# Hybrid layer: gated linear attention, multiscale pooling, MLP and final norm

A Trainium2 kernel in Tile, and a series of changes to it. Each change is traced through the code, then its result is given.

The kernel streams `wts` in 2048-column chunks through `raw`, splits each into an F32R `hi` part and a residual `lo`, and accumulates three products per tile in PSUM slots of tag `acc`. Key, value, query, gate, pooling, output and MLP strips follow one another in a fixed order on TensorE, while ScalarE and VectorE split weights and evacuate results. Small steps such as `rms1_end`, `gates`, `back`, `output` and `gla_T` wait in the Python list `side`; `ws_strip` pops four of them per call and `as_chunk` pops two, so the list order fixes the program order. The pool `gq` lives until `gstack.close()`, after which `lp` and `zt` reuse its bytes. Semaphores and slot waits are generated from the tile accesses in program order, with four slots each for tags "m", "tmp", "acc" and "gp".

## The reference

~~~python
import jax, jax.numpy as jnp
from jax import lax
import numpy as np
D_MODEL = 2048
BATCH = 1
SEQ = 256
DEPTH = 1
N_META = 16
CHUNK = 64
MIX_WIDTH = D_MODEL
GLA_WIDTH = MIX_WIDTH // 2
POOL_WIDTH = MIX_WIDTH - GLA_WIDTH
GLA_HEADS = 4
GLA_DV = GLA_WIDTH // GLA_HEADS
GLA_DK = GLA_DV // 2
GLA_KW = GLA_HEADS * GLA_DK
GATE_RANK = 16
GATE_TAU = 16.0
POOL_WINDOWS = (2, 4, 8, 16)
POOL_GROUPS = len(POOL_WINDOWS)
POOL_GC = POOL_WIDTH // POOL_GROUPS
D_FF = 4 * D_MODEL
EPS = 1e-6
SPLIT_POINTS = (
    GLA_KW,
    2 * GLA_KW,
    2 * GLA_KW + GLA_WIDTH,
    2 * GLA_KW + 2 * GLA_WIDTH,
    2 * GLA_KW + 2 * GLA_WIDTH + GATE_RANK,
)
D_IN = 2 * GLA_KW + 2 * GLA_WIDTH + GATE_RANK + POOL_WIDTH
kernel_name = "hybrid_gla_multiscale_pool_meta"
def rmsnorm(x, w):
    xf = x.astype(jnp.float32)
    y = xf * lax.rsqrt(jnp.mean(xf * xf, axis=-1, keepdims=True) + EPS)
    return (y * w.astype(jnp.float32)).astype(x.dtype)
def gla_chunked(q, k, v, logg):
    B, T, H, DK = q.shape
    DV = v.shape[-1]
    N = T // CHUNK
    def chunks(a):
        return a.reshape(B, N, CHUNK, H, a.shape[-1]).transpose(0, 3, 1, 2, 4)
    q, k, v, logg = chunks(q), chunks(k), chunks(v), chunks(logg)
    G = jnp.cumsum(logg, axis=3)
    G_last = G[:, :, :, -1:, :]
    q_dec = q * jnp.exp(G)
    k_inv = k * jnp.exp(-G)
    causal = jnp.tril(jnp.ones((CHUNK, CHUNK), dtype=bool))
    scores = jnp.einsum('bhncd,bhnsd->bhncs', q_dec, k_inv)
    scores = jnp.where(causal, scores, 0.0)
    o_intra = jnp.einsum('bhncs,bhnsv->bhncv', scores, v)
    k_to_end = k * jnp.exp(G_last - G)
    dS = jnp.einsum('bhncd,bhncv->bhndv', k_to_end, v)
    decay = jnp.exp(G_last[:, :, :, 0, :])
    def step(S, inp):
        dec, ds = inp
        return dec[..., None] * S + ds, S
    S0 = jnp.zeros((B, H, DK, DV), jnp.float32)
    _, S_prev = lax.scan(step, S0, (decay.transpose(2, 0, 1, 3), dS.transpose(2, 0, 1, 3, 4)))
    S_prev = S_prev.transpose(1, 2, 0, 3, 4)
    o_inter = jnp.einsum('bhncd,bhndv->bhncv', q_dec, S_prev)
    o = o_intra + o_inter
    return o.transpose(0, 2, 3, 1, 4).reshape(B, T, H, DV)
def multiscale_pool(pu, pool_w, pool_scale):
    B, L, _ = pu.shape
    xg = pu.astype(jnp.float32).reshape(B, L, POOL_GROUPS, POOL_GC)
    cs = jnp.pad(jnp.cumsum(xg, axis=1), ((0, 0), (1, 0), (0, 0), (0, 0)))
    t = jnp.arange(L)
    win = jnp.array(POOL_WINDOWS, dtype=jnp.int32)
    lo = jnp.maximum(t[:, None] + 1 - win[None, :], 0)
    g_idx = jnp.arange(POOL_GROUPS)[None, :]
    window_sum = cs[:, 1:] - cs[:, lo, g_idx]
    count = (t[:, None] + 1 - lo).astype(jnp.float32)[None, :, :, None]
    y = window_sum / count - xg
    y = jnp.einsum('blgc,gcd->blgd', y, pool_w.astype(jnp.float32))
    return y.reshape(B, L, POOL_WIDTH) * pool_scale.astype(jnp.float32)
def hybrid_layer(h, norm1_w, w_in, gate_w2, gate_b, gla_norm_w, pool_w, pool_scale,
                 w_out, norm2_w, mlp_w1, mlp_w2):
    B, L, _ = h.shape
    u = rmsnorm(h, norm1_w)
    proj = u @ w_in
    q, k, v, r, glr, pu = jnp.split(proj, SPLIT_POINTS, axis=-1)
    g_raw = (glr @ gate_w2 + gate_b).astype(jnp.float32)
    logg = jax.nn.log_sigmoid(g_raw) / GATE_TAU
    pad = (-N_META) % CHUNK
    def heads(a, d):
        a = a.astype(jnp.float32).reshape(B, L, GLA_HEADS, d)
        return jnp.pad(a, ((0, 0), (pad, 0), (0, 0), (0, 0)))
    o = gla_chunked(heads(q, GLA_DK) * (GLA_DK ** -0.5), heads(k, GLA_DK),
                    heads(v, GLA_DV), heads(logg, GLA_DK))[:, pad:]
    o = rmsnorm(o, gla_norm_w)
    gate_out = jax.nn.silu(r.astype(jnp.float32)).reshape(B, L, GLA_HEADS, GLA_DV)
    o_gla = (o * gate_out).reshape(B, L, GLA_WIDTH)
    o_pool = multiscale_pool(pu, pool_w, pool_scale)
    mixed = jnp.concatenate([o_gla, o_pool], axis=-1).astype(h.dtype)
    h = h + mixed @ w_out
    z = rmsnorm(h, norm2_w) @ mlp_w1
    h = h + jnp.square(jax.nn.relu(z)) @ mlp_w2
    return h
def setup_inputs(seed: int = 0) -> dict:
    key = jax.random.key(seed)
    ks = jax.random.split(key, 16)
    f32 = jnp.float32
    nrm = lambda k, shape, s: jax.random.normal(k, shape, f32) * s
    return {
        "x": nrm(ks[0], (BATCH, SEQ, D_MODEL), 1.0),
        "meta_tokens": nrm(ks[1], (N_META, D_MODEL), 1.0),
        "norm1_w": 1.0 + nrm(ks[2], (DEPTH, D_MODEL), 0.02),
        "w_in": nrm(ks[3], (DEPTH, D_MODEL, D_IN), D_MODEL ** -0.5),
        "gate_w2": nrm(ks[4], (DEPTH, GATE_RANK, GLA_KW), GATE_RANK ** -0.5),
        "gate_b": nrm(ks[5], (DEPTH, GLA_KW), 0.1),
        "gla_norm_w": 1.0 + nrm(ks[6], (DEPTH, GLA_DV), 0.02),
        "pool_w": nrm(ks[7], (DEPTH, POOL_GROUPS, POOL_GC, POOL_GC), POOL_GC ** -0.5),
        "pool_scale": 1.0 + nrm(ks[8], (DEPTH, POOL_WIDTH), 0.1),
        "w_out": nrm(ks[9], (DEPTH, MIX_WIDTH, D_MODEL), MIX_WIDTH ** -0.5),
        "norm2_w": 1.0 + nrm(ks[10], (DEPTH, D_MODEL), 0.02),
        "mlp_w1": nrm(ks[11], (DEPTH, D_MODEL, D_FF), D_MODEL ** -0.5),
        "mlp_w2": nrm(ks[12], (DEPTH, D_FF, D_MODEL), D_FF ** -0.5),
        "final_norm_w": 1.0 + nrm(ks[13], (D_MODEL,), 0.02),
    }
def reference(x, meta_tokens, norm1_w, w_in, gate_w2, gate_b, gla_norm_w, pool_w,
              pool_scale, w_out, norm2_w, mlp_w1, mlp_w2, final_norm_w):
    B = x.shape[0]
    meta = jnp.broadcast_to(meta_tokens[None].astype(x.dtype), (B, N_META, D_MODEL))
    h = jnp.concatenate([meta, x], axis=1)
    for i in range(DEPTH):
        h = hybrid_layer(h, norm1_w[i], w_in[i], gate_w2[i], gate_b[i], gla_norm_w[i],
                         pool_w[i], pool_scale[i], w_out[i], norm2_w[i], mlp_w1[i], mlp_w2[i])
    h = rmsnorm(h, final_norm_w)
    return h[:, N_META:]
_drawn_inputs = setup_inputs
def setup_inputs(seed=0):
    import zlib
    import numpy as np
    out = dict(_drawn_inputs(seed))
    spreads = {}
    factors = {'norm1_w': 3.012,
     'gate_b': 3.486,
     'gla_norm_w': 20.308,
     'norm2_w': 10.806,
     'final_norm_w': 21.343,
     'pool_scale': 3.202}
    for name, (base, spread) in spreads.items():
        noise = np.random.default_rng([zlib.crc32(name.encode()), seed]).standard_normal(out[name].shape)
        drawn = base * np.exp(spread * noise) if base else spread * noise
        out[name] = __import__('jax').numpy.asarray(drawn.astype(out[name].dtype))
    for name, factor in factors.items():
        out[name] = (out[name] * factor).astype(out[name].dtype)
    return out
~~~

## The kernel

This version passes the check below.

~~~python
from contextlib import ExitStack
import concourse.bass as bass
import concourse.tile as tile
from concourse import mybir
from concourse._compat import with_exitstack
F32 = mybir.dt.float32
F32R = mybir.dt.float32r
I32 = mybir.dt.int32
AF = mybir.ActivationFunctionType
ALU = mybir.AluOpType
PSUM = bass.MemoryType.PSUM
P = 128
D = 2048
KD = D // P
S = 256
NT = S // P
META = 16
L = META + S
H = 4
DK = 128
DV = 256
RANK = 16
FF = 4 * D
GROUPS = 8
EPS = 1e-6
MAGIC = 0x5F3759DF
C_TRI, C_AFH, C_AFT, C_AFM, C_ID, C_ONE, C_MASK = 0, 128, 192, 320, 336, 464, 592
N_TRI, N_CONST = 336, 720
@with_exitstack
def hybrid_gla_pool_kernel(
    ctx: ExitStack,
    tc: tile.TileContext,
    wts: bass.AP,
    xT: bass.AP,
    x: bass.AP,
    meta: bass.AP,
    w_glr: bass.AP,
    gate_w2: bass.AP,
    rows: bass.AP,
    cols: bass.AP,
    pool_w: bass.AP,
    const: bass.AP,
    out: bass.AP,
):
    nc = tc.nc
    act, dve, pe = nc.scalar, nc.vector, nc.tensor
    cp = ctx.enter_context(tc.tile_pool(name="cp", bufs=1))
    big = ctx.enter_context(tc.tile_pool(name="big", bufs=1))
    mp = ctx.enter_context(tc.tile_pool(name="mp", bufs=4))
    rawp = ctx.enter_context(tc.tile_pool(name="rawp", bufs=3))
    hip = ctx.enter_context(tc.tile_pool(name="hip", bufs=4))
    lop = ctx.enter_context(tc.tile_pool(name="lop", bufs=4))
    accp = ctx.enter_context(tc.tile_pool(name="accp", bufs=4, space=PSUM))
    gpp = ctx.enter_context(tc.tile_pool(name="gpp", bufs=4, space=PSUM))
    gt = ctx.enter_context(tc.tile_pool(name="gt", bufs=4))
    gstack = ctx.enter_context(ExitStack())
    gq = gstack.enter_context(tc.tile_pool(name="gq", bufs=1))
    def acc():
        return accp.tile([P, 512], F32, tag="acc", name="acc")
    def gp():
        return gpp.tile([P, 512], F32, tag="gp", name="gp")
    def split(raw, hi, lo):
        act.copy(out=hi, in_=raw)
        dve.tensor_tensor(out=lo, in0=raw, in1=hi.bitcast(F32), op=ALU.subtract)
    side = []
    def idle():
        pass
    def run_side(n=1):
        for _ in range(min(n, len(side))):
            side.pop(0)()
    def raw_chunk(ci, parts=1):
        raw = rawp.tile([P, 2048], F32, tag="raw", name="raw")
        n = 2048 // parts
        for i in range(parts):
            nc.sync.dma_start(out=raw[:, i * n : (i + 1) * n], in_=wts[ci, :, i * n : (i + 1) * n])
        return raw
    def halves(raw):
        res = []
        for hf in range(2):
            hi = hip.tile([P, 1024], F32R, tag="hi", name="hi")
            lo = lop.tile([P, 1024], F32R, tag="lo", name="lo")
            split(raw[:, hf * 1024 : (hf + 1) * 1024], hi, lo)
            res.append((hi, lo))
        return res
    cst = cp.tile([P, N_CONST], F32, name="cst")
    ident = cst[:, C_ID : C_ID + P]
    col = cp.tile([P, 24], F32, name="col")
    n2, psc = col[:, 0:16], col[:, 16:24]
    one = cp.tile([P, 1], F32, name="one")
    dve.memset(one, 1.0)
    warm = cp.tile([P, 512], mybir.dt.bfloat16, name="warm")
    dve.memset(warm, 1.0)
    ps = gp()
    for _ in range(9):
        pe.matmul(ps, warm[:, :P], warm, start=True, stop=True)
    warm = cp.tile([P, 1], F32, name="warm1")
    act.activation(warm, one, AF.Exp)
    u_hi = big.tile([P, KD, L], F32R, tag="u_hi", name="u_hi")
    u_lo = big.tile([P, KD, L], F32R, tag="u_lo", name="u_lo")
    def load_x(k0, n):
        st = mp.tile([P, 4, L + 1], F32, tag="m", name="xTs")
        nc.sync.dma_start(out=st[:, :n], in_=xT[:, k0 : k0 + n, :])
        return st
    def make_u(k, st):
        w = st[:, L : L + 1]
        act.activation(u_hi[:, k, :], st[:, :L], AF.Copy, scale=w)
        dve.scalar_tensor_tensor(
            out=u_lo[:, k, :], in0=st[:, :L], scalar=w,
            in1=u_hi[:, k, :].bitcast(F32), op0=ALU.mult, op1=ALU.subtract,
        )
    early = gq.tile([P, 768], F32, tag="gw0", name="early")
    glr_raw, gb = early[:, 512:], early[:, :512]
    g2 = gq.tile([48, 512], F32, tag="gw1", name="g2")
    gnw = gq.tile([P, DV], F32, name="gnw")
    def rsqrt(dst, ssq, n, parts, w):
        v = cp.tile([P, w], F32, tag="rs_v", name="rs_v", bufs=2)[:parts]
        a = cp.tile([P, w], F32, tag="rs_a", name="rs_a", bufs=2)[:parts]
        dve.tensor_scalar(out=v, in0=ssq, scalar1=1.0 / n, scalar2=EPS, op0=ALU.mult, op1=ALU.add)
        dve.tensor_scalar(
            out=dst.bitcast(I32), in0=v.bitcast(I32), scalar1=-0.5, scalar2=float(MAGIC),
            op0=ALU.mult, op1=ALU.add,
        )
        for _ in range(3):
            dve.tensor_tensor(out=a, in0=v, in1=dst, op=ALU.mult)
            dve.scalar_tensor_tensor(out=a, in0=a, scalar=-0.5, in1=dst, op0=ALU.mult, op1=ALU.mult)
            dve.scalar_tensor_tensor(out=dst, in0=a, scalar=1.5, in1=dst, op0=ALU.add, op1=ALU.mult)
    ssq1 = cp.tile([P, 3], F32, name="ssq1")
    dve.memset(ssq1, 1.0)
    rstd = cp.tile([P, 3], F32, name="rstd")
    rbc = cp.tile([P, L], F32, name="rbc")
    def rms1():
        for t in range(3):
            n = P if t < 2 else META
            xn = mp.tile([P, D], F32, tag="m", name="xn")
            nc.sync.dma_start(out=xn[:n], in_=x[:, t, :] if t < 2 else meta)
            act.activation(xn[:n], xn[:n], AF.Square, accum_out=ssq1[:n, t : t + 1])
    def rms1_end():
        rsqrt(rstd, ssq1, D, P, 3)
    def rms1_rows():
        ps = gp()
        for t in range(3):
            n = P if t < 2 else META
            o = META + t * P if t < 2 else 0
            dg = gt.tile([P, P], F32, tag="sm", name="dg")
            dve.tensor_scalar(
                out=dg[:n, :n], in0=ident[:n, :n], scalar1=rstd[:n, t : t + 1], scalar2=None, op0=ALU.mult
            )
            pe.matmul(ps[:, o : o + n], cst[:n, C_ONE : C_ONE + P], dg[:n, :n], start=True, stop=True)
        dve.tensor_copy(out=rbc, in_=ps[:, :L])
    def ws_strip(raws, lo_t, side=None):
        n = L - lo_t
        ps = [acc(), acc()]
        for c, raw in enumerate(raws):
            if callable(raw):
                raw = raw()
            for hf, (hi, lo) in enumerate(halves(raw)):
                for j in range(4):
                    k = c * 8 + hf * 4 + j
                    for m in range(2):
                        o = ps[m][:, :n]
                        cs = slice(j * 256 + m * P, j * 256 + (m + 1) * P)
                        pe.matmul(o, hi[:, cs], u_hi[:, k, lo_t:L], start=k == 0, stop=False)
                        pe.matmul(o, hi[:, cs], u_lo[:, k, lo_t:L], start=False, stop=False)
                        pe.matmul(o, lo[:, cs], u_hi[:, k, lo_t:L], start=False, stop=k == KD - 1)
                run_side()
        return [p[:, :n] for p in ps]
    def as_chunk(ps, ci, a_hi, a_lo, off, ks, k0, first, last):
        hs = halves(raw_chunk(ci))
        for j in range(4):
            hi, lo = hs[j // 2]
            cs = slice((j % 2) * 512, (j % 2 + 1) * 512)
            k = k0 + j
            for t in range(NT):
                ts = slice(off + t * P, off + (t + 1) * P)
                st, sp = first and j == 0, last and j == 3
                pe.matmul(ps[t], a_hi[:, k, ts], hi[:, cs], start=st, stop=False)
                pe.matmul(ps[t], a_hi[:, k, ts], lo[:, cs], start=False, stop=False)
                pe.matmul(ps[t], a_lo[:, k, ts], hi[:, cs], start=False, stop=sp)
            if j % 2:
                run_side()
    kp = [acc() for _ in range(H)]
    for c in range(4):
        raw = rawp.tile([P, 2048], F32, tag="raw", name="raw")
        xs = {}
        if c == 0:
            steps = ((0, 1), (1, 1), (2, 2))
        else:
            steps = ((0, 4),)
        for o, n in steps:
            st = load_x(4 * c + o, n)
            for j in range(n):
                xs[o + j] = st[:, j]
            nc.sync.dma_start(
                out=raw[:, o * 512 : (o + n) * 512], in_=wts[c, :, o * 512 : (o + n) * 512]
            )
        w = []
        for hf in range(2):
            hi = hip.tile([P, 1024], F32R, tag="hi", name="hi")
            lo = lop.tile([P, 1024], F32R, tag="lo", name="lo")
            for j in (2 * hf, 2 * hf + 1):
                make_u(4 * c + j, xs[j])
                cs = slice((j % 2) * 512, (j % 2 + 1) * 512)
                split(raw[:, j * 512 : (j + 1) * 512], hi[:, cs], lo[:, cs])
            w.append((hi, lo))
        for jj in ((0,), (1,), (2, 3)) if c == 0 else ((0, 1), (2, 3)) if c < 3 else ((0, 1, 2, 3),):
            for m in range(H):
                for j in jj:
                    k = 4 * c + j
                    hi, lo = w[j // 2]
                    o = kp[m][:, :L]
                    cs = slice((j % 2) * 512 + m * P, (j % 2) * 512 + (m + 1) * P)
                    pe.matmul(o, hi[:, cs], u_hi[:, k, :], start=k == 0, stop=False)
                    pe.matmul(o, hi[:, cs], u_lo[:, k, :], start=False, stop=False)
                    pe.matmul(o, lo[:, cs], u_hi[:, k, :], start=False, stop=k == KD - 1)
    ci = 4
    nc.sync.dma_start(out=glr_raw, in_=w_glr)
    nc.sync.dma_start(out=cst, in_=const)
    nc.sync.dma_start(out=col, in_=cols)
    nc.sync.dma_start(out=g2, in_=gate_w2)
    nc.sync.dma_start(out=gb, in_=rows[:, 0:512].partition_broadcast(P))
    nc.sync.dma_start(out=gnw, in_=rows[:, 512:768].partition_broadcast(P))
    kT = [gq.tile([P, L], F32, name=f"kT{h}") for h in range(H)]
    for m in range(H):
        if m % 2:
            dve.tensor_copy(out=kT[m], in_=kp[m][:, :L])
        else:
            act.copy(out=kT[m], in_=kp[m][:, :L])
    def norm_k():
        for m in range(H):
            dve.tensor_tensor(out=kT[m], in0=kT[m], in1=rbc, op=ALU.mult)
    def norm_k_late():
        rms1_rows()
        norm_k()
    cr = gq.tile([P, N_TRI], F32R, name="cr")
    act.copy(out=cr, in_=cst[:, :N_TRI])
    side += [rms1, idle, idle, rms1_end, idle, norm_k_late]
    def ws_next(lo_t=0):
        nonlocal ci
        a, b = ci, ci + 1
        ci += 2
        return ws_strip([lambda: raw_chunk(a), lambda: raw_chunk(b)], lo_t)
    gl = gq.tile([P, KD, 48], F32R, tag="vn2", name="gl")
    glr_v = glr_raw.rearrange("p (k c) -> p k c", c=RANK)
    dve.memset(gl.bitcast(F32), 0.0)
    act.copy(out=gl[:, :, 0:16], in_=glr_v)
    dve.tensor_tensor(
        out=gl[:, :, 32:48], in0=glr_v, in1=gl[:, :, 0:16].bitcast(F32), op=ALU.subtract
    )
    ps = acc()
    for k in range(KD):
        pe.matmul(ps[:48, :L], gl[:, k, :], u_hi[:, k, :], start=k == 0, stop=False)
        pe.matmul(ps[:48, :L], gl[:, k, :], u_lo[:, k, :], start=False, stop=k == KD - 1)
    glrT = gq.tile([48, L], F32, name="glrT")
    act.copy(out=glrT, in_=ps[:48, :L])
    lgs = []
    def log_gates():
        lg, l_hi, l_lo = (mp.tile([P, 3, 512], d, tag="m", name="lg") for d in (F32, F32R, F32R))
        lgs.extend((l_hi, l_lo))
        g = mp.tile([P, 3, 512], F32, tag="m", name="g")
        dve.memset(g[:, 2], 0.0)
        for t in (2, 0, 1):
            n = P if t < 2 else META
            o = META + t * P if t < 2 else 0
            ps = gp()
            pe.matmul(ps[:n], glrT[:, o : o + n], g2, start=True, stop=True)
            dve.scalar_tensor_tensor(
                out=g[:n, t], in0=ps[:n], scalar=rstd[:n, t : t + 1], in1=gb[:n], op0=ALU.mult, op1=ALU.add
            )
        act.activation(lg, g, AF.Abs)
        act.activation(lg, lg, AF.Exp, scale=-1.0)
        act.activation(lg, lg, AF.Ln, bias=1.0)
        dve.scalar_tensor_tensor(out=lg, in0=g, scalar=0.0, in1=lg, op0=ALU.min, op1=ALU.subtract)
        split(lg, l_hi, l_lo)
    eG = [gq.tile([P, S], F32, name=f"eG{h}") for h in range(H)]
    ki = [gq.tile([P, S], F32, name=f"ki{h}") for h in range(H)]
    ke = [gq.tile([P, L], F32, name=f"ke{h}") for h in range(H)]
    ken = [gq.tile([P, 2 * DK], F32, name=f"ken{h}") for h in range(H)]
    dtot = gq.tile([P, H], F32, name="dtot")
    def gates(h, t):
        hs = slice(h * DK, (h + 1) * DK)
        ps = gp()
        if t < 2:
            n = 320 if t == 0 else 192
            r = cr[:, C_TRI : C_TRI + n]
            for i in range(2):
                pe.matmul(ps[:, :n], lgs[i][:, t, hs], r, start=i == 0, stop=i == 1)
            ts = slice(t * P, (t + 1) * P)
            act.activation(eG[h][:, ts], ps[:, 0:128], AF.Exp)
            act.activation(ki[h][:, ts], ps[:, 0:128], AF.Exp, scale=-1.0)
            act.activation(ke[h][:, 144 + 64 * t : 208 + 64 * t], ps[:, 128:192], AF.Exp)
            if t == 0:
                act.activation(ke[h][:, 16:144], ps[:, 192:320], AF.Exp)
        else:
            r = cr[:META, C_AFM : C_AFM + META]
            for i in range(2):
                pe.matmul(ps[:, :META], lgs[i][:META, 2, hs], r, start=i == 0, stop=i == 1)
            act.activation(ke[h][:, :META], ps[:, :META], AF.Exp)
            dve.tensor_tensor(out=ki[h], in0=kT[h][:, META:], in1=ki[h], op=ALU.mult)
            dve.tensor_tensor(out=ke[h][:, :144], in0=kT[h][:, :144], in1=ke[h][:, :144], op=ALU.mult)
            kv = ke[h][:, 144:].rearrange("p (t c) -> p t c", t=2)
            dve.tensor_tensor(
                out=kv, in0=kT[h][:, META:].rearrange("p (t c) -> p t c", t=2)[:, :, :64], in1=kv, op=ALU.mult
            )
            dve.tensor_tensor(
                out=dtot[:, h : h + 1], in0=eG[h][:, 63:64], in1=eG[h][:, 127:128], op=ALU.mult
            )
    def k_natural(h):
        ps = gp()
        pe.transpose(ps[:, :P], ke[h][:, META : META + P], ident)
        pe.transpose(ps[:META, P : 2 * P], ke[h][:, :META], ident)
        act.copy(out=ken[h][:, :P], in_=ps[:, :P])
        act.copy(out=ken[h][:META, P : 2 * P], in_=ps[:META, P : 2 * P])
    side += [log_gates, idle, idle]
    for h in range(H):
        for t in range(3):
            side.append(lambda h=h, t=t: gates(h, t))
    for h in range(H):
        side.append(lambda h=h: k_natural(h))
    vn = [gq.tile([P if t < 2 else META, H * DV], F32, tag=f"vn{t}", name=f"vn{t}") for t in range(3)]
    def values(i, p):
        vT = gt.tile([P, 544], F32, tag="tmp", name="vT")
        for m in range(2):
            dve.tensor_copy(out=vT[:, m * L : (m + 1) * L], in_=p[m])
        def back():
            for t in range(3):
                n = P if t < 2 else META
                o = META + t * P if t < 2 else 0
                ps = gp()
                for m in range(2):
                    pe.transpose(ps[:n, m * P : (m + 1) * P], vT[:, m * L + o : m * L + o + n], ident)
                act.activation(
                    vn[t][:, i * 256 : (i + 1) * 256], ps[:n, :256], AF.Copy, scale=rstd[:n, t : t + 1]
                )
        side.insert(0, back)
    for i in range(4):
        values(i, ws_next())
    qd = [gq.tile([P, S], F32, name=f"qd{h}") for h in range(H)]
    qi = [gq.tile([P, S], F32, name=f"qi{h}") for h in range(H)]
    st = mp.tile([P, H, 2, DV], F32, tag="m", name="st")
    sc = [gq.tile([P, S], F32, name=f"sc{h}") for h in range(H)]
    gw = [gq.tile([P, H * DV], F32, tag=f"gw{t}", name=f"gw{t}") for t in range(2)]
    ssqo = cp.tile([P, 2 * H], F32, name="ssqo")
    rso = cp.tile([P, 2 * H], F32, name="rso")
    def evac_q(h, p):
        dve.tensor_tensor(out=qd[h], in0=p, in1=rbc[:, META:], op=ALU.mult)
        dve.scalar_tensor_tensor(
            out=qd[h], in0=qd[h], scalar=float(DK) ** -0.5, in1=eG[h], op0=ALU.mult, op1=ALU.mult
        )
        qv, iv = (q[h].rearrange("p (t c) -> p t c", t=2) for q in (qd, qi))
        act.copy(out=iv[:, :, :64], in_=qv[:, :, :64])
        for t in range(2):
            dve.tensor_scalar(
                out=iv[:, t, 64:], in0=qv[:, t, 64:], scalar1=eG[h][:, t * P + 63 : t * P + 64],
                scalar2=None, op0=ALU.mult,
            )
    def states(h):
        vs = slice(h * DV, (h + 1) * DV)
        ps = gp()
        pe.matmul(ps[:, :DV], ken[h][:META, P : 2 * P], vn[2][:, vs], start=True, stop=True)
        act.copy(out=st[:, h, 0], in_=ps[:, :DV])
        ps = gp()
        pe.matmul(ps[:, :DV], ken[h][:, :P], vn[0][:, vs], start=True, stop=True)
        dve.scalar_tensor_tensor(
            out=st[:, h, 1], in0=st[:, h, 0], scalar=dtot[:, h : h + 1],
            in1=ps[:, :DV], op0=ALU.mult, op1=ALU.add,
        )
    def scores(h):
        ps = gp()
        dve.memset(sc[h], 0.0)
        for t in range(2):
            ts = slice(t * P, (t + 1) * P)
            pe.matmul(ps[:, ts], ki[h][:, ts], qd[h][:, ts], start=True, stop=True)
            pe.matmul(
                ps[:64, 256 + 64 * t : 320 + 64 * t], ke[h][:, 144 + 64 * t : 208 + 64 * t],
                qd[h][:, t * P + 64 : (t + 1) * P], start=True, stop=True,
            )
        for t in range(2):
            ts = slice(t * P, (t + 1) * P)
            dve.copy_predicated(
                out=sc[h][:, ts], mask=cst[:, C_MASK : C_MASK + P].bitcast(I32), data=ps[:, ts]
            )
        act.copy(
            out=sc[h][:64].rearrange("p (t c) -> p t c", t=2)[:, :, 64:],
            in_=ps[:64, 256:384].rearrange("p (t c) -> p t c", t=2),
        )
    def output(h, t):
        vs = slice(h * DV, (h + 1) * DV)
        ts = slice(t * P, (t + 1) * P)
        ps = gp()
        pe.matmul(ps[:, :DV], qi[h][:, ts], st[:, h, t], start=True, stop=False)
        pe.matmul(ps[:, :DV], sc[h][:, ts], vn[t][:, vs], start=False, stop=True)
        i = t * H + h
        junk = gt.tile([P, 544], F32, tag="tmp", name="junk")[:, :DV]
        act.activation(junk, ps[:, :DV], AF.Square, accum_out=ssqo[:, i : i + 1])
        dve.tensor_tensor(out=gw[t][:, vs], in0=ps[:, :DV], in1=gw[t][:, vs], op=ALU.mult)
    def evac_r(s, ps):
        for t in range(2):
            g = gw[t][:, s * 512 : (s + 1) * 512]
            act.activation(g, ps[t], AF.Silu, scale=rstd[:, t : t + 1])
            for h in range(2):
                dve.tensor_tensor(
                    out=g[:, h * DV : (h + 1) * DV], in0=g[:, h * DV : (h + 1) * DV], in1=gnw, op=ALU.mult
                )
    for i in range(2):
        p = ws_next(META)
        for m in range(2):
            evac_q(2 * i + m, p[m])
            side.append(lambda h=2 * i + m: states(h))
            side.append(lambda h=2 * i + m: scores(h))
    def evac_hl(hi, lo, ps):
        act.copy(out=hi, in_=ps)
        dve.tensor_tensor(out=lo, in0=ps, in1=hi.bitcast(F32), op=ALU.subtract)
    for s in range(2):
        rp = [acc(), acc()]
        for c in range(4):
            as_chunk(rp, ci, u_hi, u_lo, META, 4, 4 * c, c == 0, c == 3)
            ci += 1
        evac_r(s, rp)
        for h in (2 * s, 2 * s + 1):
            for t in range(2):
                side.append(lambda h=h, t=t: output(h, t))
    mg = []
    def gla_norm(t):
        rsqrt(rso[:, t * H : (t + 1) * H], ssqo[:, t * H : (t + 1) * H], DV, P, H)
        for h in range(H):
            vs = slice(h * DV, (h + 1) * DV)
            dve.tensor_scalar(
                out=gw[t][:, vs], in0=gw[t][:, vs], scalar1=rso[:, t * H + h : t * H + h + 1],
                scalar2=None, op0=ALU.mult,
            )
    def gla_T(t, b):
        if not mg:
            mg.append(mp.tile([P, 8, S], F32R, tag="m", name="mg_hi"))
            mg.append(mp.tile([P, 8, S], F32R, tag="m", name="mg_lo"))
        ps = gp()
        for j in range(4):
            k = b * 4 + j
            pe.transpose(ps[:, j * P : (j + 1) * P], gw[t][:, k * P : (k + 1) * P], ident)
        pv = ps.rearrange("p (j c) -> p j c", c=P)
        ts = slice(t * P, (t + 1) * P)
        evac_hl(mg[0][:, 4 * b : 4 * b + 4, ts], mg[1][:, 4 * b : 4 * b + 4, ts], pv)
    for t in range(2):
        side.append(lambda t=t: gla_norm(t))
        for b in range(2):
            side.append(lambda t=t, b=b: gla_T(t, b))
    mo = []
    def pooling(g, p):
        pu = gt.tile([P, 2, L], F32, tag="tmp", name="pu")
        for m in range(2):
            dve.tensor_tensor(out=pu[:, m], in0=p[m], in1=rbc, op=ALU.mult)
        pw = gt.tile([P, 2, 256], F32, tag="pw", name="pw", bufs=2)
        nc.sync.dma_start(out=pw, in_=pool_w[:, g])
        def rest():
            cur, lo = pu, 0
            for i in range(g + 1):
                w = 1 << i
                nxt = gt.tile([P, 2, L], F32, tag="tmp", name="win")
                lo += w
                dve.tensor_tensor(
                    out=nxt[:, :, lo:], in0=cur[:, :, lo:], in1=cur[:, :, lo - w : L - w], op=ALU.add
                )
                cur = nxt
            y = gt.tile([P, 2, L], F32, tag="tmp", name="y")[:, :, META:]
            dve.scalar_tensor_tensor(
                out=y, in0=cur[:, :, META:], scalar=1.0 / (2 << g), in1=pu[:, :, META:],
                op0=ALU.mult, op1=ALU.subtract,
            )
            wh = gt.tile([P, 4, 256], F32R, tag="wh", name="wh", bufs=1)
            wl = gt.tile([P, 4, 256], F32R, tag="wl", name="wl", bufs=1)
            split(pw, wh[:, :2], wl[:, :2])
            split(y, wh[:, 2:], wl[:, 2:])
            if not mo:
                mo.append(mp.tile([P, 8, S], F32R, tag="m", name="mo_hi"))
                mo.append(mp.tile([P, 8, S], F32R, tag="m", name="mo_lo"))
            for m in range(2):
                ps = gp()
                for k in range(2):
                    ms = slice(m * P, (m + 1) * P)
                    pe.matmul(ps[:, :S], wh[:, k, ms], wh[:, 2 + k], start=k == 0, stop=False)
                    pe.matmul(ps[:, :S], wh[:, k, ms], wl[:, 2 + k], start=False, stop=False)
                    pe.matmul(ps[:, :S], wl[:, k, ms], wh[:, 2 + k], start=False, stop=k == 1)
                c = 2 * g + m
                act.activation(mo[0][:, c], ps[:, :S], AF.Copy, scale=psc[:, c : c + 1])
                dve.scalar_tensor_tensor(
                    out=mo[1][:, c], in0=ps[:, :S], scalar=psc[:, c : c + 1],
                    in1=mo[0][:, c].bitcast(F32), op0=ALU.mult, op1=ALU.subtract,
                )
        return rest
    for g in range(4):
        p = ws_next()
        if g == 3:
            while side:
                side.pop(0)()
        side.append(pooling(g, p))
    gstack.close()
    lp = ctx.enter_context(tc.tile_pool(name="lp", bufs=1))
    zt = ctx.enter_context(tc.tile_pool(name="zt", bufs=3))
    h = lp.tile([P, NT, D], F32, name="h")
    for t in range(NT):
        nc.sync.dma_start(out=h[:, t, :], in_=x[:, t, :])
    fw = lp.tile([P, D], F32, name="fw")
    nc.gpsimd.dma_start(out=fw, in_=rows[:, 768 : 768 + D].partition_broadcast(P))
    dve.tensor_scalar(out=fw, in0=fw, scalar1=-1.0 / 8192.0, scalar2=None, op0=ALU.mult)
    ssq2 = cp.tile([P, NT, 4], F32, name="ssq2")
    rs2 = cp.tile([P, NT], F32, name="rs2")
    tot = cp.tile([P, NT], F32, name="tot")
    ssq3 = cp.tile([P, NT, 5], F32, name="ssq3")
    rs3 = cp.tile([P, NT], F32, name="rs3")
    u2_hi = big.tile([P, KD, S], F32R, tag="u_hi", name="u2_hi")
    u2_lo = big.tile([P, KD, S], F32R, tag="u_lo", name="u2_lo")
    def add_h(p, t, a, b, ssq=None):
        hs = h[:, t, a:b]
        dve.tensor_tensor(out=hs, in0=p, in1=hs, op=ALU.add)
        if ssq is not None:
            junk = zt.tile([P, 512], F32, tag="r", name="junk2")[:, : b - a]
            act.activation(junk, hs, AF.Square, accum_out=ssq)
    def turn4(src):
        ps = gp()
        for j in range(4):
            pe.transpose(ps[:, j * P : (j + 1) * P], src[:, j * P : (j + 1) * P], ident)
        return ps
    def make_u2(s, t):
        ps = turn4(h[:, t, s * 512 : (s + 1) * 512])
        ts = slice(t * P, (t + 1) * P)
        for j in range(4):
            k = 4 * s + j
            pj = ps[:, j * P : (j + 1) * P]
            act.activation(u2_hi[:, k, ts], pj, AF.Copy, scale=n2[:, k : k + 1])
            dve.scalar_tensor_tensor(
                out=u2_lo[:, k, ts], in0=pj, scalar=n2[:, k : k + 1],
                in1=u2_hi[:, k, ts].bitcast(F32), op0=ALU.mult, op1=ALU.subtract,
            )
    wo = {}
    for src, s in (("g", 0), ("g", 1), ("o", 0), ("o", 1), ("g", 2), ("o", 2), ("g", 3), ("o", 3)):
        if src == "g":
            wo[s] = [acc(), acc()]
        a = mg if src == "g" else mo
        for c in range(2):
            as_chunk(wo[s], ci, a[0], a[1], 0, 4, 4 * c, src == "g" and c == 0, src == "o" and c == 1)
            ci += 1
        if src == "o":
            for t in range(NT):
                add_h(wo[s][t], t, s * 512, (s + 1) * 512, ssq2[:, t, s : s + 1])
            for t in range(NT):
                side.append(lambda s=s, t=t: make_u2(s, t))
    for t in range(NT):
        dve.tensor_reduce(out=tot[:, t : t + 1], in_=ssq2[:, t, :], axis=mybir.AxisListType.X, op=ALU.add)
    rsqrt(rs2, tot, D, P, NT)
    dve.tensor_tensor(out=rs2, in0=rs2, in1=rs2, op=ALU.mult)
    rz = {}
    def mlp1(g):
        nonlocal ci
        z_hi = mp.tile([P, 8, S], F32R, tag="m", name="z_hi")
        z_lo = mp.tile([P, 8, S], F32R, tag="m", name="z_lo")
        rz[g] = (z_hi, z_lo)
        for s in range(2):
            ps = [acc(), acc()]
            for c in range(4):
                as_chunk(ps, ci, u2_hi, u2_lo, 0, 4, 4 * c, c == 0, c == 3)
                ci += 1
            for t in range(NT):
                r = zt.tile([P, 512], F32, tag="r", name="r")
                act.activation(r, ps[t], AF.Relu, scale=rs2[:, t : t + 1])
                q = zt.tile([P, 512], F32, tag="q", name="q")
                dve.scalar_tensor_tensor(
                    out=q, in0=ps[t], scalar=0.0, in1=r, op0=ALU.max, op1=ALU.mult
                )
                def back(s=s, t=t, q=q):
                    pv = turn4(q).rearrange("p (j c) -> p j c", c=P)
                    ts = slice(t * P, (t + 1) * P)
                    evac_hl(z_hi[:, 4 * s : 4 * s + 4, ts], z_lo[:, 4 * s : 4 * s + 4, ts], pv)
                side.append(back)
    def mlp2(g):
        nonlocal ci
        z_hi, z_lo = rz.pop(g)
        for s in range(4):
            ps = [acc(), acc()]
            for c in range(2):
                as_chunk(ps, ci, z_hi, z_lo, 0, 4, 4 * c, c == 0, c == 1)
                ci += 1
            for t in range(NT):
                add_h(ps[t], t, s * 512, (s + 1) * 512)
    mlp1(0)
    for g in range(1, GROUPS):
        mlp1(g)
        mlp2(g - 1)
    z_hi, z_lo = rz.pop(GROUPS - 1)
    e_hi = big.tile([P, KD, S], F32R, tag="u_hi", name="e_hi").rearrange("p k c -> p (k c)")
    e_lo = big.tile([P, KD, S], F32R, tag="u_lo", name="e_lo").rearrange("p k c -> p (k c)")
    def finish(t, n):
        dve.tensor_reduce(out=tot[:, t : t + 1], in_=ssq3[:, t, :n], axis=mybir.AxisListType.X, op=ALU.add)
        v, a, y = (cp.tile([P, 1], F32, name=f"fin{i}{t}") for i in range(3))
        dve.tensor_scalar(out=v, in0=tot[:, t : t + 1], scalar1=1.0 / D, scalar2=EPS, op0=ALU.mult, op1=ALU.add)
        dve.tensor_scalar(
            out=y.bitcast(I32), in0=v.bitcast(I32), scalar1=-0.5, scalar2=float(MAGIC), op0=ALU.mult, op1=ALU.add
        )
        f = 3.0
        for i in range(3):
            dve.scalar_tensor_tensor(out=a, in0=y, scalar=v, in1=y, op0=ALU.mult, op1=ALU.mult)
            o = y if i < 2 else rs3[:, t : t + 1]
            dve.scalar_tensor_tensor(out=o, in0=a, scalar=-f, in1=y, op0=ALU.add, op1=ALU.mult)
            f = 12.0 if i == 0 else 768.0
        for s in range(4):
            hs = h[:, t, s * 512 : (s + 1) * 512]
            if s % 2:
                act.activation(hs, hs, AF.Copy, scale=rs3[:, t : t + 1])
            else:
                dve.tensor_scalar(out=hs, in0=hs, scalar1=rs3[:, t : t + 1], scalar2=None, op0=ALU.mult)
            nc.sync.dma_start(out=out[t * P : (t + 1) * P, s * 512 : (s + 1) * 512], in_=hs)
    tail = []
    for s in range(4):
        ws = []
        for c in range(2):
            raw = raw_chunk(ci)
            ci += 1
            if s == 2:
                for hf in range(2):
                    o = c * 2048 + hf * 1024
                    hi, lo = e_hi[:, o : o + 1024], e_lo[:, o : o + 1024]
                    split(raw[:, hf * 1024 : (hf + 1) * 1024], hi, lo)
                    ws.append((hi, lo))
            else:
                ws += halves(raw)
        tail.append(ws)
        todo = ((0, (s,)), (1, (s,))) if s < 2 else () if s == 2 else ((0, (2, 3)), (1, (2, 3)))
        for t, strips in todo:
            for q in strips:
                parts = 2 if (t, q) == (1, 3) else 1
                w = 512 // parts
                for i in range(parts):
                    ps = acc()
                    for k in range(8):
                        hi, lo = tail[q][k // 2]
                        cs = slice((k % 2) * 512 + i * w, (k % 2) * 512 + (i + 1) * w)
                        ts = slice(t * P, (t + 1) * P)
                        pe.matmul(ps[:, :w], z_hi[:, k, ts], hi[:, cs], start=k == 0, stop=False)
                        pe.matmul(ps[:, :w], z_hi[:, k, ts], lo[:, cs], start=False, stop=False)
                        pe.matmul(ps[:, :w], z_lo[:, k, ts], hi[:, cs], start=False, stop=k == 7)
                    a = q * 512 + i * w
                    add_h(ps[:, :w], t, a, a + w, ssq3[:, t, q + i : q + i + 1])
                    dve.tensor_tensor(
                        out=h[:, t, a : a + w], in0=h[:, t, a : a + w], in1=fw[:, a : a + w], op=ALU.mult
                    )
            if s == 3:
                finish(t, 4 + t)
def _weights(np, w_in, w_out, w1, w2):
    def ws(a):
        n = a.shape[1] // 256
        b = a.reshape(2, 8, P, n, 256).transpose(3, 0, 2, 1, 4)
        return b.reshape(n * 2, P, 2048)
    def st(a):
        c, n = a.shape[0] // 512, a.shape[1] // 512
        b = a.reshape(c, 4, P, n, 512).transpose(3, 0, 2, 1, 4)
        return b.reshape(n, c, P, 2048)
    parts = [st(w_in[:, 512:1024]).reshape(-1, P, 2048), ws(w_in[:, 1024:2048]), ws(w_in[:, 0:512])]
    parts.append(st(w_in[:, 2048:3072]).reshape(-1, P, 2048))
    parts.append(ws(w_in[:, 3088:4112]))
    o = st(w_out)
    for s, half in ((0, 0), (1, 0), (0, 1), (1, 1), (2, 0), (2, 1), (3, 0), (3, 1)):
        parts.append(o[s, 2 * half : 2 * half + 2])
    a, b = st(w1), st(w2)
    def m1(g):
        parts.append(a[2 * g : 2 * g + 2].reshape(-1, P, 2048))
    def m2(g):
        parts.append(b[:, 2 * g : 2 * g + 2].reshape(-1, P, 2048))
    m1(0)
    for g in range(1, GROUPS):
        m1(g)
        m2(g - 1)
    m2(GROUPS - 1)
    return np.concatenate(parts, axis=0)
def _constants(np):
    c = np.zeros((P, N_CONST), np.float32)
    i = np.arange(P)
    same = (i[:, None] // 64) == (i[None, :] // 64)
    upto = same & (i[:, None] <= i[None, :])
    c[:, C_ID : C_ID + P] = np.eye(P)
    c[:, C_TRI : C_TRI + P] = upto / 16.0
    c[:, C_AFH : C_AFH + 64] = (same & (i[:, None] > i[None, :]))[:, :64] / 16.0
    c[:, C_AFT : C_AFT + P] = (i[:, None] > i[None, :]) / 16.0
    c[:, C_ONE : C_ONE + P] = 1.0
    c[:, C_MASK : C_MASK + P] = upto
    j = np.arange(META)
    c[:META, C_AFM : C_AFM + META] = (j[:, None] > j[None, :]) / 16.0
    return c
def kernel(**inputs):
    import numpy as np
    import concourse.bacc as bacc
    from concourse.bass_utils import run_bass_kernel_spmd
    f = {n: np.asarray(a) for n, a in inputs.items()}
    x, meta = f["x"][0], f["meta_tokens"]
    w_in = f["w_in"][0]
    seq = np.concatenate([meta, x], axis=0)
    g2 = np.zeros((48, 512), np.float32)
    g2[0:16] = f["gate_w2"][0]
    g2[32:48] = f["gate_w2"][0]
    arrays = {
        "wts": _weights(np, w_in, f["w_out"][0], f["mlp_w1"][0], f["mlp_w2"][0]),
        "xT": np.concatenate([seq, f["norm1_w"]], axis=0).T.reshape(KD, P, L + 1).transpose(1, 0, 2),
        "x": x.reshape(NT, P, D).transpose(1, 0, 2),
        "meta": meta,
        "w_glr": w_in[:, 3072:3088].reshape(KD, P, RANK).transpose(1, 0, 2).reshape(P, KD * RANK),
        "gate_w2": g2,
        "rows": np.concatenate([f["gate_b"][0], f["gla_norm_w"][0], f["final_norm_w"]])[None, :],
        "cols": np.concatenate(
            [f["norm2_w"][0].reshape(KD, P).T,
             f["pool_scale"][0].reshape(8, P).T], axis=1),
        "pool_w": f["pool_w"][0].reshape(4, 2, P, 256).transpose(2, 0, 1, 3),
        "const": _constants(np),
    }
    arrays = {f"in_{n}": np.ascontiguousarray(a) for n, a in arrays.items()}
    nc = bacc.Bacc("TRN2", target_bir_lowering=False, num_devices=1)
    args = [
        nc.dram_tensor(n, a.shape, mybir.dt.from_np(a.dtype), kind="ExternalInput").ap()
        for n, a in arrays.items()
    ]
    args.append(nc.dram_tensor("out_0", (S, D), F32, kind="ExternalOutput").ap())
    with tile.TileContext(nc) as tc:
        hybrid_gla_pool_kernel(tc, *args)
    r = run_bass_kernel_spmd(nc, [arrays], core_ids=[0])
    return np.asarray(r.results[0]["out_0"]).reshape(1, S, D)
~~~

## The check

Each version is built for the chip and then run in the instruction-level simulator with its race detector on. The run must end, and the outputs must be finite and agree with the reference within bounds. A version can fail by a data race (a PSUM bank conflict among them), a semaphore race, a deadlock, NaN or inf, wrong values, a read of memory that it has not written, or a refusal by the build. The simulator fills memory that was never written with NaN and refuses most reads of bytes that still belong to an earlier tile. Tile gives a tile its slot at its first write; tiles of one tag take their slots in the order in which the code first writes them, while other ready work may be reordered; a deadlock over slots is found when the kernel is built.

## Change 1, to the kernel above

~~~diff
--- before.py
+++ after.py
@@ -128,12 +128,13 @@
     dve.memset(ssq1, 1.0)
     rstd = cp.tile([P, 3], F32, name="rstd")
     rbc = cp.tile([P, L], F32, name="rbc")
-    def rms1():
-        for t in range(3):
-            n = P if t < 2 else META
-            xn = mp.tile([P, D], F32, tag="m", name="xn")
-            nc.sync.dma_start(out=xn[:n], in_=x[:, t, :] if t < 2 else meta)
-            act.activation(xn[:n], xn[:n], AF.Square, accum_out=ssq1[:n, t : t + 1])
+    xn = {}
+    def rms1_load(t):
+        xn[t] = mp.tile([P, D], F32, tag="m", name="xn")
+        nc.sync.dma_start(out=xn[t] if t < 2 else xn[t][:META], in_=x[:, t, :] if t < 2 else meta)
+    def rms1_sum(t):
+        v = xn[t] if t < 2 else xn[t][:META]
+        act.activation(v, v, AF.Square, accum_out=ssq1[: P if t < 2 else META, t : t + 1])
     def rms1_end():
         rsqrt(rstd, ssq1, D, P, 3)
     def rms1_rows():
@@ -233,7 +234,13 @@
         norm_k()
     cr = gq.tile([P, N_TRI], F32R, name="cr")
     act.copy(out=cr, in_=cst[:, :N_TRI])
-    side += [rms1, idle, idle, rms1_end, idle, norm_k_late]
+    for t in range(3):
+        side.append(lambda t=t: rms1_sum(t))
+    side += [idle, rms1_end, idle, norm_k_late]
+    def first_loads():
+        for t in range(3):
+            rms1_load(t)
+    side.insert(0, first_loads)
     def ws_next(lo_t=0):
         nonlocal ci
         a, b = ci, ci + 1
@@ -312,8 +319,8 @@
         act.copy(out=ken[h][:META, P : 2 * P], in_=ps[:META, P : 2 * P])
     side += [log_gates, idle, idle]
     for h in range(H):
-        for t in range(3):
-            side.append(lambda h=h, t=t: gates(h, t))
+        for t in range(2):
+            side.append(lambda h=h, t=t: [gates(h, i) for i in ((0,), (1, 2))[t]])
     for h in range(H):
         side.append(lambda h=h: k_natural(h))
     vn = [gq.tile([P if t < 2 else META, H * DV], F32, tag=f"vn{t}", name=f"vn{t}") for t in range(3)]
@@ -331,7 +338,7 @@
                 act.activation(
                     vn[t][:, i * 256 : (i + 1) * 256], ps[:n, :256], AF.Copy, scale=rstd[:n, t : t + 1]
                 )
-        side.insert(0, back)
+        side.insert(side.index(norm_k_late) + 1 if norm_k_late in side else 0, back)
     for i in range(4):
         values(i, ws_next())
     qd = [gq.tile([P, S], F32, name=f"qd{h}") for h in range(H)]
@@ -449,7 +456,7 @@
         for m in range(2):
             dve.tensor_tensor(out=pu[:, m], in0=p[m], in1=rbc, op=ALU.mult)
         pw = gt.tile([P, 2, 256], F32, tag="pw", name="pw", bufs=2)
-        nc.sync.dma_start(out=pw, in_=pool_w[:, g])
+        nc.gpsimd.dma_start(out=pw, in_=pool_w[:, g])
         def rest():
             cur, lo = pu, 0
             for i in range(g + 1):
@@ -460,25 +467,20 @@
                     out=nxt[:, :, lo:], in0=cur[:, :, lo:], in1=cur[:, :, lo - w : L - w], op=ALU.add
                 )
                 cur = nxt
-            y = gt.tile([P, 2, L], F32, tag="tmp", name="y")[:, :, META:]
+            y = gt.tile([P, 2, L], F32, tag="tmp", name="y")
             dve.scalar_tensor_tensor(
-                out=y, in0=cur[:, :, META:], scalar=1.0 / (2 << g), in1=pu[:, :, META:],
+                out=y[:, :, META:], in0=cur[:, :, META:], scalar=1.0 / (2 << g), in1=pu[:, :, META:],
                 op0=ALU.mult, op1=ALU.subtract,
             )
-            wh = gt.tile([P, 4, 256], F32R, tag="wh", name="wh", bufs=1)
-            wl = gt.tile([P, 4, 256], F32R, tag="wl", name="wl", bufs=1)
-            split(pw, wh[:, :2], wl[:, :2])
-            split(y, wh[:, 2:], wl[:, 2:])
             if not mo:
                 mo.append(mp.tile([P, 8, S], F32R, tag="m", name="mo_hi"))
                 mo.append(mp.tile([P, 8, S], F32R, tag="m", name="mo_lo"))
             for m in range(2):
                 ps = gp()
                 for k in range(2):
-                    ms = slice(m * P, (m + 1) * P)
-                    pe.matmul(ps[:, :S], wh[:, k, ms], wh[:, 2 + k], start=k == 0, stop=False)
-                    pe.matmul(ps[:, :S], wh[:, k, ms], wl[:, 2 + k], start=False, stop=False)
-                    pe.matmul(ps[:, :S], wl[:, k, ms], wh[:, 2 + k], start=False, stop=k == 1)
+                    pe.matmul(
+                        ps[:, :S], pw[:, k, m * P : (m + 1) * P], y[:, k, META:], start=k == 0, stop=k == 1
+                    )
                 c = 2 * g + m
                 act.activation(mo[0][:, c], ps[:, :S], AF.Copy, scale=psc[:, c : c + 1])
                 dve.scalar_tensor_tensor(
@@ -491,7 +493,7 @@
         if g == 3:
             while side:
                 side.pop(0)()
-        side.append(pooling(g, p))
+        side.insert(1, pooling(g, p))
     gstack.close()
     lp = ctx.enter_context(tc.tile_pool(name="lp", bufs=1))
     zt = ctx.enter_context(tc.tile_pool(name="zt", bufs=3))
@@ -499,8 +501,10 @@
     for t in range(NT):
         nc.sync.dma_start(out=h[:, t, :], in_=x[:, t, :])
     fw = lp.tile([P, D], F32, name="fw")
-    nc.gpsimd.dma_start(out=fw, in_=rows[:, 768 : 768 + D].partition_broadcast(P))
-    dve.tensor_scalar(out=fw, in0=fw, scalar1=-1.0 / 8192.0, scalar2=None, op0=ALU.mult)
+    def load_fw():
+        nc.sync.dma_start(out=fw, in_=rows[:, 768 : 768 + D].partition_broadcast(P))
+    def scale_fw():
+        dve.tensor_scalar(out=fw, in0=fw, scalar1=-1.0 / 8192.0, scalar2=None, op0=ALU.mult)
     ssq2 = cp.tile([P, NT, 4], F32, name="ssq2")
     rs2 = cp.tile([P, NT], F32, name="rs2")
     tot = cp.tile([P, NT], F32, name="tot")
@@ -581,6 +585,7 @@
             for t in range(NT):
                 add_h(ps[t], t, s * 512, (s + 1) * 512)
     mlp1(0)
+    side += [load_fw, idle, idle, idle, scale_fw]
     for g in range(1, GROUPS):
         mlp1(g)
         mlp2(g - 1)
~~~

The change splits `rms1` into load and sum steps, pairs `gates` steps, moves `back` and `pooling` within `side`, multiplies `pool_w` unsplit, and defers `fw`. Two things are to be checked: whether `rms1_end` has written `rstd` before any `back` reads it, and whether the four slots of tag "m" suffice for `st`, `mo` and `mg` in the new order of first writes.

`back` reads `scale=rstd[:n, t : t + 1]`, and the only writer is `rsqrt(rstd, ssq1, D, P, 3)` in `rms1_end`. Each `ws_strip` pops four entries; the first takes `first_loads` and three `rms1_sum`. `values(0)` then finds `norm_k_late` at index 3 and inserts `back` at 4. The second strip pops the four entries in front, `rms1_end` among them. `values(1)` inserts at 0, and both `back` steps run in the third strip, behind the write.

After the `xTs` tiles, tag "m" is first written in the order three `xn`, `g`, `lg`, `l_hi`, `l_lo`, `st`, two `mo`, two `mg`. The last `gates` entry, final reader of `l_hi` and `l_lo`, is popped in the second query strip, before `states(0)` writes `st`. `output(3, 1)`, the last reader of `st`, is popped in the strip of `g == 0`. The strip of `g == 1` pops `gla_norm(0)`, the first `rest`, then `gla_T(0, 0)`, so two `mo` and two `mg` tiles take four slots whose owners have finished. `z_hi` and `z_lo` follow only after the `wo` loop.

`fw` is scaled during `mlp1(1)` and after that read only in the tail.

Verdict: it passes the check.

Result: the version passed the check.

## Change 2, to the kernel above

~~~diff
--- before.py
+++ after.py
@@ -88,12 +88,7 @@
     n2, psc = col[:, 0:16], col[:, 16:24]
     one = cp.tile([P, 1], F32, name="one")
     dve.memset(one, 1.0)
-    warm = cp.tile([P, 512], mybir.dt.bfloat16, name="warm")
-    dve.memset(warm, 1.0)
-    ps = gp()
-    for _ in range(9):
-        pe.matmul(ps, warm[:, :P], warm, start=True, stop=True)
-    warm = cp.tile([P, 1], F32, name="warm1")
+    warm = cp.tile([P, 1], F32, name="warm")
     act.activation(warm, one, AF.Exp)
     u_hi = big.tile([P, KD, L], F32R, tag="u_hi", name="u_hi")
     u_lo = big.tile([P, KD, L], F32R, tag="u_lo", name="u_lo")
@@ -108,16 +103,20 @@
             out=u_lo[:, k, :], in0=st[:, :L], scalar=w,
             in1=u_hi[:, k, :].bitcast(F32), op0=ALU.mult, op1=ALU.subtract,
         )
-    early = gq.tile([P, 768], F32, tag="gw0", name="early")
-    glr_raw, gb = early[:, 512:], early[:, :512]
-    g2 = gq.tile([48, 512], F32, tag="gw1", name="g2")
+    glr_raw = gq.tile([P, KD * RANK], F32, name="glr_raw")
+    g2 = gq.tile([48, 512], F32, name="g2")
+    gb = gq.tile([P, 512], F32, name="gb")
     gnw = gq.tile([P, DV], F32, name="gnw")
     def rsqrt(dst, ssq, n, parts, w):
         v = cp.tile([P, w], F32, tag="rs_v", name="rs_v", bufs=2)[:parts]
         a = cp.tile([P, w], F32, tag="rs_a", name="rs_a", bufs=2)[:parts]
         dve.tensor_scalar(out=v, in0=ssq, scalar1=1.0 / n, scalar2=EPS, op0=ALU.mult, op1=ALU.add)
         dve.tensor_scalar(
-            out=dst.bitcast(I32), in0=v.bitcast(I32), scalar1=-0.5, scalar2=float(MAGIC),
+            out=a.bitcast(I32), in0=v.bitcast(I32), scalar1=1, scalar2=None,
+            op0=ALU.logical_shift_right,
+        )
+        dve.tensor_scalar(
+            out=dst.bitcast(I32), in0=a.bitcast(I32), scalar1=-1, scalar2=MAGIC,
             op0=ALU.mult, op1=ALU.add,
         )
         for _ in range(3):
@@ -125,7 +124,6 @@
             dve.scalar_tensor_tensor(out=a, in0=a, scalar=-0.5, in1=dst, op0=ALU.mult, op1=ALU.mult)
             dve.scalar_tensor_tensor(out=dst, in0=a, scalar=1.5, in1=dst, op0=ALU.add, op1=ALU.mult)
     ssq1 = cp.tile([P, 3], F32, name="ssq1")
-    dve.memset(ssq1, 1.0)
     rstd = cp.tile([P, 3], F32, name="rstd")
     rbc = cp.tile([P, L], F32, name="rbc")
     def rms1():
~~~

The change removes the warm-up matmuls and the memset of `ssq1`, gives `glr_raw`, `g2` and `gb` their own tiles, and builds the `rsqrt` seed with an integer shift. Two things are to be checked: whether the pools still fit in SBUF with the larger `gq`, and whether every element of `ssq1` that `rsqrt` reads has been written.

`gw` still declares tags `gw0` and `gw1` with 1024 floats, 4096 bytes each, so these slots keep their size. The removed `early` and the old `g2` lay inside them; now `glr_raw` (1024), `g2` (2048) and `gb` (2048) add 5120 bytes. The rest of `gq` is `gnw` 1024, `kT` 4352, `cr` 1344, three `vn` 12288, `glrT` 1088, `ke` 4352, `dtot` padded to 32, and 24576 for `eG`, `ki`, `ken`, `qd`, `qi` and `sc`. With `gw` the sum is 62368 bytes per partition.

The pools beside it hold 34816 (`big`), 32768 (`mp`), 24576 (`rawp`), 32768 (`hip`, `lop`), 23040 (`gt`) and at least 3968 in `cp` for `cst` and `rbc`. That makes at least 214304. The Trainium skill's SBUF page gives about 208 KiB usable, 212992 bytes, so `gq` cannot be placed.

Without its memset, `ssq1` keeps 112 unwritten rows in column 2, which `rsqrt` reads over all `P`. That breaks only the simulator's rule, since readers of column 2 take `rstd[:n]`, and pool placement fails earlier, in the build.

Verdict: the build refuses it.

Result: the version was refused by the build.

~~~text
ValueError: Not enough space for pool "gq" with 60.90625 kb per partition, max_allocated=0 in MemoryType.SB. There was 58.6875 kb per partition left
  Pool allocated at kernel.py:57
  line 717, in kernel: hybrid_gla_pool_kernel(tc, *args)
~~~

## Change 3, on top of change 1

~~~diff
--- before.py
+++ after.py
@@ -320,7 +320,9 @@
     side += [log_gates, idle, idle]
     for h in range(H):
         for t in range(2):
-            side.append(lambda h=h, t=t: [gates(h, i) for i in ((0,), (1, 2))[t]])
+            side.append(lambda h=h, t=t: gates(h, t))
+    for h in range(H):
+        side.append(lambda h=h: gates(h, 2))
     for h in range(H):
         side.append(lambda h=h: k_natural(h))
     vn = [gq.tile([P if t < 2 else META, H * DV], F32, tag=f"vn{t}", name=f"vn{t}") for t in range(3)]
@@ -456,7 +458,7 @@
         for m in range(2):
             dve.tensor_tensor(out=pu[:, m], in0=p[m], in1=rbc, op=ALU.mult)
         pw = gt.tile([P, 2, 256], F32, tag="pw", name="pw", bufs=2)
-        nc.gpsimd.dma_start(out=pw, in_=pool_w[:, g])
+        nc.sync.dma_start(out=pw, in_=pool_w[:, g])
         def rest():
             cur, lo = pu, 0
             for i in range(g + 1):
@@ -467,20 +469,25 @@
                     out=nxt[:, :, lo:], in0=cur[:, :, lo:], in1=cur[:, :, lo - w : L - w], op=ALU.add
                 )
                 cur = nxt
-            y = gt.tile([P, 2, L], F32, tag="tmp", name="y")
+            y = gt.tile([P, 2, L], F32, tag="tmp", name="y")[:, :, META:]
             dve.scalar_tensor_tensor(
-                out=y[:, :, META:], in0=cur[:, :, META:], scalar=1.0 / (2 << g), in1=pu[:, :, META:],
+                out=y, in0=cur[:, :, META:], scalar=1.0 / (2 << g), in1=pu[:, :, META:],
                 op0=ALU.mult, op1=ALU.subtract,
             )
+            wh = gt.tile([P, 4, 256], F32R, tag="wh", name="wh", bufs=1)
+            wl = gt.tile([P, 4, 256], F32R, tag="wl", name="wl", bufs=1)
+            split(pw, wh[:, :2], wl[:, :2])
+            split(y, wh[:, 2:], wl[:, 2:])
             if not mo:
                 mo.append(mp.tile([P, 8, S], F32R, tag="m", name="mo_hi"))
                 mo.append(mp.tile([P, 8, S], F32R, tag="m", name="mo_lo"))
             for m in range(2):
                 ps = gp()
                 for k in range(2):
-                    pe.matmul(
-                        ps[:, :S], pw[:, k, m * P : (m + 1) * P], y[:, k, META:], start=k == 0, stop=k == 1
-                    )
+                    ms = slice(m * P, (m + 1) * P)
+                    pe.matmul(ps[:, :S], wh[:, k, ms], wh[:, 2 + k], start=k == 0, stop=False)
+                    pe.matmul(ps[:, :S], wh[:, k, ms], wl[:, 2 + k], start=False, stop=False)
+                    pe.matmul(ps[:, :S], wl[:, k, ms], wh[:, 2 + k], start=False, stop=k == 1)
                 c = 2 * g + m
                 act.activation(mo[0][:, c], ps[:, :S], AF.Copy, scale=psc[:, c : c + 1])
                 dve.scalar_tensor_tensor(
~~~

The change queues `gates(h, 2)` for all heads after the other `gates` steps, loads `pw` from `nc.sync`, and restores the split `wh`/`wl` products in `pooling`. Two things are to be checked: whether both halves of `eG[h]` are written before `evac_q` reads them, and whether `st`, `mo` and `mg` obtain slots of tag "m" without a circular wait.

`side` now holds eight entries `gates(h, 0)`, `gates(h, 1)`, then four `gates(h, 2)`. The fourth value strip pops a `back`, an `idle`, `gates(0, 0)` and `gates(0, 1)`. The first query strip pops `back`, `gates(1, 0)`, `gates(1, 1)`, `gates(2, 0)`, and `evac_q` for heads 0 and 1 follows. The second pops `gates(2, 1)`, `gates(3, 0)`, `gates(3, 1)`, `gates(0, 2)` before heads 2 and 3. `gates(h, 2)` writes nothing into `eG`, so both halves precede every `evac_q`.

After the strip of `g == 0`, three outputs remain, and `side.insert(1, pooling(g, p))` puts the first `rest` behind `output(2, 1)`. In the next strip `mo_hi` and `mo_lo` are written while `output(3, 0)` and `output(3, 1)` still have to read `st`. That is three of four "m" slots, since `gates(3, 2)` has ended `l_hi` and `l_lo`. The two outputs need no "m" slot, so they finish and free `st`. `gla_T(0, 0)` comes one strip later and gives `mg_hi` the fourth slot and `mg_lo` the one of `st`.

Each `rest` runs before the next `pu` is written, so tags `tmp`, `pw`, `wh` and `wl` drain in turn.

Verdict: it passes the check.

Result: the version passed the check.

## Change 4, on top of change 3

~~~diff
--- before.py
+++ after.py
@@ -320,9 +320,7 @@
     side += [log_gates, idle, idle]
     for h in range(H):
         for t in range(2):
-            side.append(lambda h=h, t=t: gates(h, t))
-    for h in range(H):
-        side.append(lambda h=h: gates(h, 2))
+            side.append(lambda h=h, t=t: [gates(h, i) for i in ((0,), (1, 2))[t]])
     for h in range(H):
         side.append(lambda h=h: k_natural(h))
     vn = [gq.tile([P if t < 2 else META, H * DV], F32, tag=f"vn{t}", name=f"vn{t}") for t in range(3)]
@@ -508,10 +506,8 @@
     for t in range(NT):
         nc.sync.dma_start(out=h[:, t, :], in_=x[:, t, :])
     fw = lp.tile([P, D], F32, name="fw")
-    def load_fw():
-        nc.sync.dma_start(out=fw, in_=rows[:, 768 : 768 + D].partition_broadcast(P))
-    def scale_fw():
-        dve.tensor_scalar(out=fw, in0=fw, scalar1=-1.0 / 8192.0, scalar2=None, op0=ALU.mult)
+    nc.gpsimd.dma_start(out=fw, in_=rows[:, 768 : 768 + D].partition_broadcast(P))
+    dve.tensor_scalar(out=fw, in0=fw, scalar1=-1.0 / 8192.0, scalar2=None, op0=ALU.mult)
     ssq2 = cp.tile([P, NT, 4], F32, name="ssq2")
     rs2 = cp.tile([P, NT], F32, name="rs2")
     tot = cp.tile([P, NT], F32, name="tot")
@@ -592,7 +588,6 @@
             for t in range(NT):
                 add_h(ps[t], t, s * 512, (s + 1) * 512)
     mlp1(0)
-    side += [load_fw, idle, idle, idle, scale_fw]
     for g in range(1, GROUPS):
         mlp1(g)
         mlp2(g - 1)
~~~

The change merges each head's last two `gates` steps into one `side` entry and loads and scales `fw` right after its allocation, from `nc.gpsimd`. Two things are to be checked: whether `eG[h]` and `ke[h]` are complete before `evac_q` and `k_natural` read them, and whether `fw` is written only after the `gq` tiles in its bytes have had their last reads.

Each head has two entries, `gates(h, 0)` and the pair `gates(h, 1)`, `gates(h, 2)`. The fourth value strip pops both for head 0. The first query strip pops `back`, both entries of head 1 and `gates(2, 0)`; `evac_q` then reads `eG[0]` and `eG[1]`. The second pops the pair of head 2, both entries of head 3 and `k_natural(0)`, ahead of `evac_q` for heads 2 and 3. Every `k_natural(h)` stands behind all eight entries, so `ke[h][:, :144]` has its exponentials and its product with `kT[h]` by then.

`fw` lies in `lp`, opened after `gstack.close()`. The pooling strips pop four outputs; then `gla_norm(0)`, a `rest`, `gla_T(0, 0)`, `gla_T(0, 1)`; then `gla_norm(1)`, a `rest`, `gla_T(1, 0)`, `gla_T(1, 1)`; then one `rest`. Only the last `rest` outlives the close, and it touches `gt`, `mp`, `gpp` and `cp`. All accesses to `gq` thus precede the `nc.gpsimd.dma_start` in program order. The generated release of each `gq` tile depends on all its accessors, so the transfer waits for them. The in-place scaling waits for the transfer and depends on no later instruction.

Verdict: it passes the check.

Result: the version passed the check.

## Change 5, on top of change 3

~~~diff
--- before.py
+++ after.py
@@ -340,7 +340,7 @@
                 act.activation(
                     vn[t][:, i * 256 : (i + 1) * 256], ps[:n, :256], AF.Copy, scale=rstd[:n, t : t + 1]
                 )
-        side.insert(side.index(norm_k_late) + 1 if norm_k_late in side else 0, back)
+        side.insert(0, back)
     for i in range(4):
         values(i, ws_next())
     qd = [gq.tile([P, S], F32, name=f"qd{h}") for h in range(H)]
@@ -500,7 +500,7 @@
         if g == 3:
             while side:
                 side.pop(0)()
-        side.insert(1, pooling(g, p))
+        side.append(pooling(g, p))
     gstack.close()
     lp = ctx.enter_context(tc.tile_pool(name="lp", bufs=1))
     zt = ctx.enter_context(tc.tile_pool(name="zt", bufs=3))
~~~

The change always inserts `back` at the front of `side` and appends each `pooling` step at its end. Two things are to be checked: whether `rms1_end` has written `rstd` before the first `back` reads it, and whether the four slots of tag "tmp" can hold the pending `pu` tiles together with the `win` and `y` tiles that `rest` needs.

The first strip pops `first_loads` and three `rms1_sum`. `values(0)` then puts `back` in front of `idle, rms1_end`, so the second strip runs `back`, with `scale=rstd[:n, t : t + 1]`, two entries before `rms1_end` writes `rstd`. That is a read of unwritten memory, but it is met only when instructions execute; a deadlock over slots is found earlier, in the build.

Before the pooling loop `side` holds seven outputs and six `gla_norm`/`gla_T` entries. With `side.append(pooling(g, p))` the strips of `g == 0`, `1` and `2` pop twelve of these thirteen. The three calls each write a `pu` of tag "tmp". The strip of `g == 3` pops `gla_T(1, 1)` and then the three `rest` steps.

The first `rest` writes one `win`, which takes the fourth of four slots, and then needs a fifth for `y`. Its own `pu` and `win` are released only after the operation that writes `y` has read them. The other two `pu` tiles wait for the later `rest` steps, whose `win` tiles take "tmp" slots only after `y`. No slot can come free, and the circle closes.

Verdict: it deadlocks.

Result: the version deadlocked.

~~~text
DeadlockException: Deadlock detected!
Tile wh_2410 (needed by I-2412, InstTensorCopy from kernel.py::63) is waiting for a slot of tag 'wh' (without tag= or offset=, a tile's tag is its name) of pool 'gt' (bufs=1); all of that tag's slots are held by wh_2344.
Tile pw_2493 (needed by I-2494, InstDMACopy from kernel.py::461) is waiting for a slot of tag 'pw' (without tag= or offset=, a tile's tag is its name) of pool 'gt' (bufs=2); all of that tag's slots are held by pw_2108, pw_2271.
Tile y_2342 (needed by I-2343, InstTensorScalarPtr from kernel.py::473) is waiting for a slot of tag 'tmp' of pool 'gt' (bufs=4); all of that tag's slots are held by pu_1947, pu_2105, pu_2268, win_2340.
[cut]
~~~

## Change 6, on top of change 3

~~~diff
--- before.py
+++ after.py
@@ -320,9 +320,7 @@
     side += [log_gates, idle, idle]
     for h in range(H):
         for t in range(2):
-            side.append(lambda h=h, t=t: gates(h, t))
-    for h in range(H):
-        side.append(lambda h=h: gates(h, 2))
+            side.append(lambda h=h, t=t: [gates(h, i) for i in ((0,), (1, 2))[t]])
     for h in range(H):
         side.append(lambda h=h: k_natural(h))
     vn = [gq.tile([P if t < 2 else META, H * DV], F32, tag=f"vn{t}", name=f"vn{t}") for t in range(3)]
@@ -340,7 +338,7 @@
                 act.activation(
                     vn[t][:, i * 256 : (i + 1) * 256], ps[:n, :256], AF.Copy, scale=rstd[:n, t : t + 1]
                 )
-        side.insert(side.index(norm_k_late) + 1 if norm_k_late in side else 0, back)
+        side.insert(0, back)
     for i in range(4):
         values(i, ws_next())
     qd = [gq.tile([P, S], F32, name=f"qd{h}") for h in range(H)]
~~~

The change merges each head's last two `gates` steps into one `side` entry and always inserts `back` at the front of `side`. Two things are to be checked: whether `gates` has filled all of `eG[h]` before `evac_q` reads it for each head, and whether `rstd` has been written by `rms1_end` before each `back` uses it as a scale.

Each head's `gates` work is two entries, with `gates(h, 1)` and `gates(h, 2)` sharing the second. The fourth value strip pops both of head 0. The first query strip pops `back`, both of head 1 and `gates(2, 0)`, and the second pops the rest of head 2, both of head 3 and `k_natural(0)`. `evac_q` for heads 0 and 1 follows the former, for heads 2 and 3 the latter, so `eG[h]` is full each time.

`rstd` has no memset; its only writer is `rsqrt(rstd, ssq1, D, P, 3)` in `rms1_end`. The first value strip pops `first_loads` and three `rms1_sum`, leaving `idle, rms1_end, idle, norm_k_late` in front. `side.insert(0, back)` puts the first `back` ahead of them. The second strip therefore pops `back`, `idle`, `rms1_end`, `idle`.

The ScalarE `act.activation` with `scale=rstd[:n, t : t + 1]` thus precedes the VectorE write in program order, and the tracked write-after-read dependency makes that write wait for it. The read meets bytes never written. On a chip as well, the columns of head 0 in `vn` would be scaled by leftovers.

Verdict: it reads memory that it has not written, or goes out of bounds.

Result: the version read memory that it had not written, or went out of bounds.

~~~text
RuntimeError: Attempt to read data for sbuf tensor rstd_110 (id: 17) accessed memory that's uninitialized
~~~
